# Triangular-block inversion of the RWKV chain spread over 128 partitions, with elementwise work moved from GpSimd to VectorE

A Trainium2 kernel in Tile, reviewed for correctness before it was run.

## The reference

~~~python
import jax, jax.numpy as jnp
from jax import lax
import numpy as np
D_MODEL = 1024
BATCH = 1
SEQ = 2048
DEPTH = 1
DEC_BATCH = 1
DEC_SEQ = 512
PAST_LEN = 128
D_MIX = D_MODEL
D_RWKV = D_MIX // 2
D_ATTN = D_MIX - D_RWKV
RWKV_HEAD = 64
N_RWKV_HEADS = D_RWKV // RWKV_HEAD
ATTN_HEAD = 64
N_ATTN_HEADS = D_ATTN // ATTN_HEAD
DECAY_LORA = 64
ICLR_LORA = 64
RWKV_COLS = 4 * D_RWKV + DECAY_LORA + ICLR_LORA
ATTN_COLS = 4 * D_ATTN
D_IN = RWKV_COLS + ATTN_COLS
N_DIR = 2
GRID_W = 64
NA_ROWS = 8
NA_COLS = 16
RMS_EPS = 1e-6
LNX_EPS = 64e-5
kernel_name = 'hybrid_rwkv7_natten2d_encoder'
def rms_norm(x, g):
    xf = x.astype(jnp.float32)
    return xf * lax.rsqrt(jnp.mean(xf * xf, -1, keepdims=True) + RMS_EPS) * g.astype(jnp.float32)
def centred_shift(u, mu):
    prev = jnp.pad(u[:, :-1], ((0, 0), (1, 0), (0, 0)))
    nxt = jnp.pad(u[:, 1:], ((0, 0), (0, 1), (0, 0)))
    return u + mu * (0.5 * (prev + nxt) - u)
def to_scan(u):
    u = jnp.stack([u[0], jnp.flip(u[1], 1)])
    return jnp.moveaxis(u, 2, 0)
def rwkv7_step(S, inp):
    r_t, w_t, k_t, v_t, kk_t, kka_t = inp
    s_kk = jnp.einsum('zbhvk,zbhk->zbhv', S, kk_t)
    S = S * w_t[..., None, :] - s_kk[..., :, None] * kka_t[..., None, :] + v_t[..., :, None] * k_t[..., None, :]
    return S, jnp.einsum('zbhvk,zbhk->zbhv', S, r_t)
def rwkv7_bidir(zr, shift_mu, w0, w_up, a0, a_up, k_k, k_a, r_k, lnx_g, lnx_b):
    f32 = jnp.float32
    B, T, _ = zr.shape
    H, N = N_RWKV_HEADS, RWKV_HEAD
    zr = centred_shift(zr.astype(f32), shift_mu.astype(f32))
    r, k, v, gate = (zr[..., i * D_RWKV:(i + 1) * D_RWKV] for i in range(4))
    w_dn = jnp.tanh(zr[..., 4 * D_RWKV:4 * D_RWKV + DECAY_LORA])
    a_dn = zr[..., 4 * D_RWKV + DECAY_LORA:]
    w_log = -jax.nn.softplus(-(w0.astype(f32)[:, None, None, :]
                               + jnp.einsum('btl,zlc->zbtc', w_dn, w_up.astype(f32)))) - 0.5
    decay = jnp.exp(-jnp.exp(w_log))
    a = jax.nn.sigmoid(a0.astype(f32)[:, None, None, :]
                       + jnp.einsum('btl,zlc->zbtc', a_dn, a_up.astype(f32)))
    heads = lambda u: u.reshape(u.shape[:-1] + (H, N))
    kk = heads(k * k_k.astype(f32))
    kk = kk / jnp.maximum(jnp.sqrt(jnp.sum(kk * kk, -1, keepdims=True)), 1e-12)
    k_dir = heads(k[None] * (1.0 + (a - 1.0) * k_a.astype(f32)))
    r_h, v_h = heads(r), heads(v)
    a_h = heads(a)
    xs = (to_scan(jnp.stack([r_h, r_h])), to_scan(heads(decay)), to_scan(k_dir),
          to_scan(jnp.stack([v_h, v_h])), to_scan(jnp.stack([kk, kk])), to_scan(kk[None] * a_h))
    S0 = jnp.zeros((N_DIR, B, H, N, N), f32)
    _, y = lax.scan(rwkv7_step, S0, xs)
    y = jnp.moveaxis(y, 0, 2)
    y = y[0] + jnp.flip(y[1], 1)
    mu = jnp.mean(y, -1, keepdims=True)
    var = jnp.mean(jnp.square(y - mu), -1, keepdims=True)
    yn = ((y - mu) * lax.rsqrt(var + LNX_EPS)).reshape(B, T, D_RWKV)
    yn = yn * lnx_g.astype(f32) + lnx_b.astype(f32)
    bonus = jnp.sum(r_h[None] * k_dir * r_k.astype(f32), -1, keepdims=True).sum(0) * v_h
    return (yn + bonus.reshape(B, T, D_RWKV)) * jax.nn.silu(gate)
def neighbourhood_attention(q, k, v, rpb):
    f32 = jnp.float32
    B, T, H, Dh = q.shape
    rows = T // GRID_W
    kh = min(NA_ROWS, rows)
    grid = lambda u: u.reshape(B, rows, GRID_W, H, Dh)
    qg, kg, vg = grid(q), grid(k), grid(v)
    row = jnp.arange(rows)
    row_idx = jnp.clip(row - kh // 2, 0, rows - kh)[:, None] + jnp.arange(kh)[None, :]
    k_blk = kg[:, row_idx]
    v_blk = vg[:, row_idx]
    col = jnp.arange(GRID_W)
    col_start = jnp.clip(col - NA_COLS // 2, 0, GRID_W - NA_COLS)
    in_win = (col[None, :] >= col_start[:, None]) & (col[None, :] < col_start[:, None] + NA_COLS)
    dc_idx = jnp.clip(col[None, :] - col[:, None] + NA_COLS - 1, 0, 2 * NA_COLS - 2)
    dr_idx = row_idx - row[:, None] + NA_ROWS - 1
    bias = rpb.astype(f32)[:, :, dc_idx][:, dr_idx]
    bias = bias.transpose(1, 0, 3, 2, 4)
    scale = Dh ** -0.5
    s = jnp.einsum('brqhd,brkwhd->brhqkw', qg, k_blk).astype(f32) * scale + bias
    s = jnp.where(in_win[:, None, :], s, -jnp.inf)
    p = jax.nn.softmax(s.reshape(B, rows, H, GRID_W, kh * GRID_W), axis=-1).reshape(s.shape)
    o = jnp.einsum('brhqkw,brkwhd->brqhd', p.astype(v_blk.dtype), v_blk)
    return o.reshape(B, T, H, Dh)
def attn_branch(za, q_norm_g, k_norm_g, rpb):
    f32 = jnp.float32
    B, T, _ = za.shape
    q, k, v, gate = (za[..., i * D_ATTN:(i + 1) * D_ATTN].astype(f32) for i in range(4))
    heads = lambda u: u.reshape(B, T, N_ATTN_HEADS, ATTN_HEAD)
    q = rms_norm(heads(q), q_norm_g)
    k = rms_norm(heads(k), k_norm_g)
    o = neighbourhood_attention(q, k, heads(v), rpb)
    return o.reshape(B, T, D_ATTN) * jax.nn.silu(gate)
def mixer_layer(x, norm_g, w_in, shift_mu, w0, w_up, a0, a_up, k_k, k_a, r_k,
                lnx_g, lnx_b, q_norm_g, k_norm_g, rpb, w_out):
    h = rms_norm(x, norm_g).astype(x.dtype)
    z = jnp.einsum('btd,de->bte', h, w_in)
    y_r = rwkv7_bidir(z[..., :RWKV_COLS], shift_mu, w0, w_up, a0, a_up, k_k, k_a, r_k, lnx_g, lnx_b)
    y_a = attn_branch(z[..., RWKV_COLS:], q_norm_g, k_norm_g, rpb)
    mixed = jnp.concatenate([y_r, y_a], -1).astype(x.dtype)
    return x + jnp.einsum('bte,ed->btd', mixed, w_out)
def run_trunk(x, norm_g, w_in, shift_mu, w0, w_up, a0, a_up, k_k, k_a, r_k,
              lnx_g, lnx_b, q_norm_g, k_norm_g, rpb, w_out):
    for l in range(DEPTH):
        x = mixer_layer(x, norm_g[l], w_in[l], shift_mu[l], w0[l], w_up[l], a0[l], a_up[l],
                        k_k[l], k_a[l], r_k[l], lnx_g[l], lnx_b[l], q_norm_g[l], k_norm_g[l],
                        rpb[l], w_out[l])
    return x
def setup_inputs(seed: int = 0) -> dict:
    key = jax.random.key(seed)
    ks = jax.random.split(key, 20)
    nrm = jax.random.normal
    return {
        'x_prompt': nrm(ks[0], (BATCH, SEQ, D_MODEL), jnp.float32),
        'x_sample': nrm(ks[1], (DEC_BATCH, DEC_SEQ, D_MODEL), jnp.float32),
        'norm_g': 1.0 + 0.02 * nrm(ks[2], (DEPTH, D_MODEL), jnp.float32),
        'w_in': nrm(ks[3], (DEPTH, D_MODEL, D_IN), jnp.float32) * D_MODEL ** -0.5,
        'shift_mu': jax.random.uniform(ks[4], (DEPTH, RWKV_COLS), jnp.float32),
        'w0': jax.random.uniform(ks[5], (DEPTH, N_DIR, D_RWKV), jnp.float32, minval=-6.0, maxval=0.0),
        'w_up': 0.1 * nrm(ks[6], (DEPTH, N_DIR, DECAY_LORA, D_RWKV), jnp.float32),
        'a0': 0.5 * nrm(ks[7], (DEPTH, N_DIR, D_RWKV), jnp.float32),
        'a_up': 0.1 * nrm(ks[8], (DEPTH, N_DIR, ICLR_LORA, D_RWKV), jnp.float32),
        'k_k': 0.85 + 0.05 * nrm(ks[9], (DEPTH, D_RWKV), jnp.float32),
        'k_a': 1.0 + 0.05 * nrm(ks[10], (DEPTH, D_RWKV), jnp.float32),
        'r_k': 0.1 * nrm(ks[11], (DEPTH, N_RWKV_HEADS, RWKV_HEAD), jnp.float32),
        'lnx_g': 1.0 + 0.02 * nrm(ks[12], (DEPTH, D_RWKV), jnp.float32),
        'lnx_b': 0.02 * nrm(ks[13], (DEPTH, D_RWKV), jnp.float32),
        'q_norm_g': 1.0 + 0.02 * nrm(ks[14], (DEPTH, ATTN_HEAD), jnp.float32),
        'k_norm_g': 1.0 + 0.02 * nrm(ks[15], (DEPTH, ATTN_HEAD), jnp.float32),
        'rpb': 0.1 * nrm(ks[16], (DEPTH, N_ATTN_HEADS, 2 * NA_ROWS - 1, 2 * NA_COLS - 1), jnp.float32),
        'w_out': nrm(ks[17], (DEPTH, D_MIX, D_MODEL), jnp.float32) * D_MIX ** -0.5,
    }
def reference(x_prompt, x_sample, norm_g, w_in, shift_mu, w0, w_up, a0, a_up, k_k, k_a, r_k,
              lnx_g, lnx_b, q_norm_g, k_norm_g, rpb, w_out):
    y_prompt = run_trunk(x_prompt, norm_g, w_in, shift_mu, w0, w_up, a0, a_up, k_k, k_a, r_k,
                         lnx_g, lnx_b, q_norm_g, k_norm_g, rpb, w_out)
    y_sample = run_trunk(x_sample, norm_g, w_in, shift_mu, w0, w_up, a0, a_up, k_k, k_a, r_k,
                         lnx_g, lnx_b, q_norm_g, k_norm_g, rpb, w_out)
    return (y_prompt, y_sample)
_first_inputs = setup_inputs
def setup_inputs(seed=0):
    import zlib
    import numpy as np
    out = dict(_first_inputs(seed))
    spreads = {}
    factors = {'norm_g': 4.494,
     'w_up': 5.245,
     'k_k': 3.699,
     'k_a': 3.041,
     'lnx_g': 8.0,
     'lnx_b': 8.0,
     'q_norm_g': 8.0,
     'k_norm_g': 8.0,
     'rpb': 8.0}
    for name, (base, spread) in spreads.items():
        noise = np.random.default_rng([zlib.crc32(name.encode()), seed]).standard_normal(out[name].shape)
        drawn = base * np.exp(spread * noise) if base else spread * noise
        out[name] = __import__('jax').numpy.asarray(drawn.astype(out[name].dtype))
    for name, factor in factors.items():
        out[name] = (out[name] * factor).astype(out[name].dtype)
    return out
_narrow_inputs = setup_inputs
def setup_inputs(seed=0):
    out = dict(_narrow_inputs(seed))
    wider = {'k_k': 12.0, 'lnx_g': 12.0, 'lnx_b': 12.0, 'q_norm_g': 3.64, 'k_norm_g': 3.88, 'rpb': 5.42}
    for name, times in wider.items():
        mean = out[name].mean()
        out[name] = (mean + times * (out[name] - mean)).astype(out[name].dtype)
    return out
_drawn_inputs = setup_inputs
def setup_inputs(seed=0):
    import zlib
    import numpy as np
    out = dict(_drawn_inputs(seed))
    spreads = {}
    factors = {}
    for name, (base, spread) in spreads.items():
        noise = np.random.default_rng([zlib.crc32(name.encode()), seed]).standard_normal(out[name].shape)
        drawn = base * np.exp(spread * noise) if base else spread * noise
        out[name] = __import__('jax').numpy.asarray(drawn.astype(out[name].dtype))
    for name, factor in factors.items():
        out[name] = (out[name] * factor).astype(out[name].dtype)
    return out
~~~

## The kernel before

This version passed the check below.

Parts that the change does not touch are left out, as marked.

~~~python
import collections
import sys
import types
import numpy as np
import concourse.bass as bass
import concourse.tile as tile
from concourse import mybir
F32 = mybir.dt.float32
F32R = mybir.dt.float32r
F16 = mybir.dt.float16
BF16 = mybir.dt.bfloat16
I32 = mybir.dt.int32
AF = mybir.ActivationFunctionType
ALU = mybir.AluOpType
AX = mybir.AxisListType
PSUM = bass.MemoryType.PSUM
DRAM = bass.MemoryType.DRAM
NTOK = 2560
NTILE = 20
HALF_C = 0.5 * float(np.exp(-0.5))
NEG = -1.0e30
IN_NAMES = [
# ... lines 23 to 61 left out
def layouts(inp):
# ... lines 63 to 75 left out
    res = {
# ... lines 77 to 83 left out
        "gq": np.tile(a["q_norm_g"], (128, 1)), "gk": np.tile(a["k_norm_g"], (128, 1)),
# ... lines 85 to 87 left out
        "smask": np.tile(np.concatenate([np.zeros(1), np.ones(64)]).astype(np.float32), (128, 8)),
# ... lines 89 to 92 left out
FULL_BELOW = 0.4
FULL = (128, 128)
LAG = 20.0
class Ref:
# ... lines 97 to 112 left out
    def rearrange(self, pat, **sizes):
        return Ref(self.buf, self.steps + (lambda a: a.rearrange(pat, **sizes),), view_rearrange(self.arr, pat, sizes),
                   self.dt)
    def to_broadcast(self, shape):
        shape = list(shape)
        return Ref(self.buf, self.steps + (lambda a: a.to_broadcast(shape),), np.broadcast_to(self.arr, shape), self.dt)
# ... lines 119 to 161 left out
class Plan:
    ENGINES = ("tensor", "vector", "scalar", "gpsimd", "sync")
    NOTICE = {"tensor": {"tensor": 0.0, "vector": 0.2, "scalar": 0.2, "gpsimd": 0.2, "sync": 0.19},
# ... lines 165 to 172 left out
    def pool(self, bufs=1, **kw):
        return PlanPool(self, self.tc.alloc_tile_pool(bufs=bufs, **kw), kw.get("space") == PSUM, bufs)
    def lay(self, at, *rings):
        for tag, size, count in rings:
            self.rings.setdefault(tag, []).extend((at + i * size, at + (i + 1) * size) for i in range(count))
            at += count * size
        return at
    def tile(self, shape, dt, name, tag=None, rounded=None):
# ... lines 181 to 194 left out
        def make():
            if not self.areas:
                self.area = self.tc.alloc_tile_pool(name="sbuf", bufs=1)
            if (seg, turn) not in self.areas:
                self.areas[seg, turn] = self.area.tile([128, (top - seg) // 4], F32, tag=f"s{seg}", name="sbuf", bufs=1)
# ... lines 200 to 218 left out
    def engine(self, name):
        return PlanEngine(self, name)
    def add(self, eng, call, args, kw):
        out = kw["out"] if "out" in kw else args[0]
        writes = [a for a in (out, kw.get("accum_out")) if isinstance(a, Ref)]
# ... lines 224 to 368 left out
class Array:
    WINDOW = 4096 / 1200.0
    OFFSETS = (0.0, -0.25, -0.5, -0.75)
    HOLD, RISE = 0.33, 0.75
    SWITCH = 0.095
# ... lines 374 to 399 left out
    def run(self, start, op):
# ... lines 401 to 414 left out
        for c in self.clocks:
            c[2] += max(0.0, min(start + lost + cost, c[1] + self.WINDOW) - start - lost) * (fast if c[0] else slow)
        return lost + cost
    def choose(self, ready, start):
        modes = [m for m in ready if ready[m]]
        first = min(modes, key=lambda m: ready[m][0])
        if FULL in modes and first != FULL and self.wants_full(start):
            return FULL
# ... lines 423 to 433 left out
LINES = {}
# ... lines 435 to 438 left out
class Op:
    __slots__ = ("line", "form", "port", "n", "eng", "call", "args", "kw", "cost", "boost", "prio", "deps", "users", "left", "start", "end",
                 "done", "lane", "turn", "tail")
    def __init__(self, n, eng, call, args, kw, cost, boost):
        self.n, self.eng, self.call, self.args, self.kw, self.cost, self.boost = n, eng, call, args, kw, cost, boost
        self.deps, self.users, self.left, self.end, self.done = set(), [], 0, None, False
    def transfer(self):
        refs = [a for a in self.args if isinstance(a, Ref)]
        run = min([4096] + [a.run() for a in refs])
        return refs[0].arr.nbytes / run * (0.006 + 0.0000485 * run) / 16 + (0.17 if any(a.shape[0] == 64 for a in refs) else 0.0)
    def issue(self, nc):
        real = lambda a: a.real() if isinstance(a, Ref) else a
        at_line(self.line)(getattr(getattr(nc, self.eng), self.call), [real(a) for a in self.args],
                           {k: real(v) for k, v in self.kw.items()})
class PlanEngine:
    def __init__(self, plan, name):
        self.plan, self.name = plan, name
    def __getattr__(self, call):
        return lambda *args, **kw: self.plan.add(self.name, call, args, kw)
class PlanPool:
    def __init__(self, plan, pool, psum, bufs):
        self.plan, self.pool, self.psum, self.bufs, self.turns = plan, pool, psum, bufs, {}
    def tile(self, shape, dt, name, tag=None, bufs=None):
        tag, bufs = tag or name, bufs or self.bufs
        turn = self.turns.setdefault(tag, [])
        b = Buf(lambda: self.pool.tile(shape, dt, tag=tag, name=name, bufs=bufs), shape, dt, self.psum,
                turn[-bufs:][:1] if len(turn) >= bufs else ())
        turn.append(b)
        return b
    def ring(self, shape, dt, ring, turn):
        return self.tile(shape, dt, f"b{ring[turn % len(ring)]}", bufs=1)
    def release(self):
        self.pool.release()
def memory(plan):
    KB = 1024
    lay = plan.lay
    at = lay(0, ("idt", 512, 1), ("bkt", 512, 1), ("wsm", 288, 1), ("mut", 96, 1), ("hmu", 96, 1), ("omu", 96, 1),
             *[(t, 32, 1) for t in ("ngt", "ang", "kkt", "vsc", "w0t", "a0t", "kat", "rkt", "lgt", "lbt", "sgt", "oka")])
    at = lay(at, *[(t, 32, 2) for t in ("wpam", "wpgs", "wsam", "wsgs", "sums")], ("m", 32, 4))
    end = lay(at, *[(t, 32, 2) for t in ("ss", "rsrx", "rstx", "waam", "wags", "hs")], ("wam", 32, 3),
              *[(t, 32, 1) for t in ("gm", "g8", "rsrg", "rstg")], *[(t, 64, 2) for t in ("ssq", "rsrn", "rstn")])
    end = max(end, lay(at, ("rs", 256, 1), ("gt", 32, 6),
                       *[(t, 32, 2) for t in ("mean", "var", "rsrf", "rstf")]))
    K = end
    X = K + 40 * KB
    A = X + 80 * KB
    lay(K, ("kT", 40 * KB, 1))
    lay(X, *[(f"x{i}{b}", 8 * KB, 1) for b in (4, 0, 1, 2, 3) for i in "hl"])
    ub = A + 70 * KB
    end = ub + 6 * 2080
    plan.cuts += [X, X + 8 * KB, X + 16 * KB, X + 24 * KB, A, A + 4 * KB, A + 8 * KB, A + 12 * KB, A + 16 * KB,
                  A + 50 * KB, A + 54 * KB, A + 58 * KB, ub, end]
    lay(A, ("xt", 4 * KB, 8), ("z", 4 * KB, 2), ("jk", 2 * KB, 1), ("w256", 8 * KB, 1), ("wah", 4 * KB, 2),
        ("zh", 4 * KB, 1), ("wal", 4 * KB, 2), ("w256", 8 * KB, 1), ("gz", KB, 3), ("gain", 256, 1), ("gkt", 256, 1),
        ("idh", 256, 1))
    lay(A + 16 * KB, ("w128s", 4 * KB, 2), ("wsh", 2 * KB, 2), ("wsl", 2 * KB, 2))
    lay(end, ("sq", KB, 2))
    lay(A, ("bt", 4 * KB, 3), ("q", 4 * KB, 2), ("v", 2 * KB, 5), ("pe", 2 * KB, 2),
        ("w128", 4 * KB, 1), ("pe", 2 * KB, 2), ("o", 2 * KB, 2), ("sg", 2 * KB, 1), ("ph", KB, 3), ("pl", KB, 3),
        ("wph", 2 * KB, 2), ("wpl", 2 * KB, 2), ("sm", 2 * KB, 4), ("ub", 2080, 6))
    lay(K, ("SC", 4 * KB, 7), ("AT", 2 * KB, 4), ("X", 4 * KB, 1))
    lay(A, ("lw0", 2 * KB, 1), ("lw1", 2 * KB, 1), ("uph0", KB, 1), ("upl0", KB, 1), ("uph1", KB, 1), ("upl1", KB, 1),
        ("rt", 2 * KB, 2), ("kt", 2 * KB, 2), ("smt", 2080, 1), ("s2", 2080, 1), ("Em", 2080, 1), ("E", 2080, 1),
        ("tha", 2 * KB, 1), ("AK", 2 * KB, 2), ("mkt", KB, 1), ("st", 512, 2), ("rkb", 512, 2),
        ("QR", 2 * KB, 5), ("bs", 2 * KB, 1), ("tmp", KB, 1), ("zs0", 512, 2), ("zs1", 512, 2))
    lay(A + 50 * KB, ("wrh", 2 * KB, 2), ("wrl", 2 * KB, 2), ("AT", 2 * KB, 1), ("QR", 2 * KB, 1))
    lay(end, ("fy", 2 * KB, 1))
    lay(X, ("xx", 4 * KB, 4), ("wrh", 2 * KB, 2), ("wrl", 2 * KB, 2), ("UV", 2 * KB, 6), ("yt", 2 * KB, 3),
        ("QR", 2 * KB, 5), ("AT", 2 * KB, 4), ("SC", 4 * KB, 3), ("qrz", 2 * KB, 2), ("rd", 4 * KB, 1))
    lay(A, ("wl", 2 * KB, 4), ("ml", 2 * KB, 4))
def encoder_layer(tc, x, wr, wa, wo, ng, mu, up, w0, a0, kk, ka, rk, lg, lb, gq, gk,
                  b_top, b_mid, b_bot, b_smp, ident, mask, sgn, smask, blk, y):
    plan = Plan(tc)
    T, V, S, G, D = (plan.engine(e) for e in Plan.ENGINES)
    biases = [b_top, b_mid, b_mid, b_bot, b_smp]
    dr = plan.pool(name="dr", bufs=1, space=DRAM)
    ps = plan.pool(name="ps", bufs=1, space=PSUM)
    banks = {"a": (0, 1, 5, 6), "g": (5, 6), "x": (2, 3, 4), "inv": (7,), "rw": (5, 6), "sh": (5, 6), "sc": (0, 1), "pt": (2, 3, 4),
             "p0": (2, 3), "acc": (5, 6), "z": (0, 1), "in": (2, 3, 4), "insh": (2, 3, 4), "last": (5, 6), "out": (2, 3, 4, 5)}
    turns = collections.Counter()
    def bank(kind, shape=(128, 512), dt=F32):
        ring = banks[kind]
        turns[ring] += 1
        return ps.tile(list(shape), dt, f"b{ring[turns[ring] % len(ring)]}")
    tile = plan.tile
    memory(plan)
# ... lines 525 to 544 left out
    ang = tile([128, 8], F32, name="ang")
    V.scalar_tensor_tensor(out=ang, in0=ngt, scalar=-1.0, in1=ngt, op0=ALU.mult, op1=ALU.max)
    hmu = tile([128, 17], F32, name="hmu")
    omu = tile([128, 17], F32, name="omu")
    V.tensor_scalar(out=hmu, in0=mut, scalar1=0.5, scalar2=None, op0=ALU.mult)
    V.tensor_scalar(out=omu, in0=mut, scalar1=-1.0, scalar2=1.0, op0=ALU.mult, op1=ALU.add)
    def dram(shape, name, dt=F32):
        return dr.tile(shape, dt, name=name)
# ... lines 553 to 555 left out
    vtok = [[dram([512, 128], f"vtok{p}_{b}") for b in range(5)] for p in range(4)]
    ssd = [[dram([2, 8, 2, 64], f"ssd{p}_{b}") for b in range(5)] for p in range(4)]
    qtd = [[dram([128, 8, 128], f"qtd{b}_{j}", F16) for j in range(4)] for b in range(5)]
    vad = dram([NTOK, 2, 512], "vad", F16)
# ... lines 560 to 563 left out
    def rsqrt(v, n, tag):
        r = tile([128, n], F32, tag="rsr" + tag, name="rsq_r")
        t = tile([128, n], F32, tag="rst" + tag, name="rsq_t")
        V.tensor_scalar(out=r[:].bitcast(I32), in0=v[:].bitcast(I32), scalar1=1, scalar2=-1,
                        op0=ALU.logical_shift_right, op1=ALU.bitwise_xor)
        V.tensor_scalar(out=r[:].bitcast(I32), in0=r[:].bitcast(I32), scalar1=0x5F3759E0, scalar2=None, op0=ALU.add)
        for _ in range(3):
            V.scalar_tensor_tensor(out=t, in0=r, scalar=-0.5, in1=r, op0=ALU.mult, op1=ALU.mult)
            V.tensor_tensor(out=t, in0=t, in1=v, op=ALU.mult)
            V.scalar_tensor_tensor(out=r, in0=t, scalar=1.5, in1=r, op0=ALU.add, op1=ALU.mult)
        return r
    def natural(ap):
        return ap.rearrange("p (r t c) -> p t r c", t=4, c=16)
    def tiled(ap):
        return ap.rearrange("p (t r c) -> p t r c", t=4, c=16)
    def wprep(src, n, tag, m1=None, w=None):
# ... lines 580 to 749 left out
    for b in range(5):
        x_block(b)
        if b == 1:
            first.append(attn_weights(*groups[1]))
        for i, W in enumerate(first):
            attn_block(W, b - i)
    attn_block(first[1], 4)
    later = list(range(5, 17))
    for g in groups[2:]:
        W = attn_weights(*g)
# ... lines 760 to 772 left out
    def rwkv_group(gi, hi, lo):
        return {"gi": gi, "p": (gi - 1) // 4, "part": "krvg"[(gi - 1) % 4] if gi else "l", "hi": hi, "lo": lo,
                "m1": wsm[:, gi]}
    def rwkv_block(take, W, b, xhb, xlb):
        pa = bank(take)
        n = 0
        for wt, xx in (("lo", xhb), ("hi", xlb), ("hi", xhb)):
            for k in range(8):
                T.matmul(pa, W[wt][:, k], xx[k], start=n == 0, stop=n == 23)
                n += 1
        ub = tile([128, 514], F32, tag="ub", name="ub")
        S.activation(out=natural(ub[:, 1:513]), in_=tiled(pa[:]), func=AF.Copy, scale=W["m1"][:, 3:4])
        last = W.pop("last", None)
        if last is None:
            G.memset(ub[:, 0:1], 0.0)
        else:
            G.tensor_copy(ub[:, 0:1], last[:, 512:513])
            G.tensor_copy(last[:, 513:514], ub[:, 1:2])
            shifted(take, W, b - 1, last)
        if b < 3:
            W["last"] = ub
        else:
            G.memset(ub[:, 513:514], 0.0)
            shifted(take, W, b, ub)
    def shifted(take, W, b, ub):
        gi, p, part = W["gi"], W["p"], W["part"]
        temp = lambda shape, name: tile(shape, F32, tag="sm", name=name)
        sm = temp([128, 512], "sm")
        G.tensor_tensor(out=sm, in0=ub[:, 0:512], in1=ub[:, 2:514], op=ALU.add)
        z = temp([128, 512], "zz")
        S.activation(out=z, in_=ub[:, 1:513], func=AF.Copy, scale=omu[:, gi:gi + 1])
        V.scalar_tensor_tensor(out=z, in0=sm, scalar=hmu[:, gi:gi + 1], in1=z, op0=ALU.mult, op1=ALU.add)
        if part == "l":
            S.activation(out=z[0:64], in_=z[0:64], func=AF.Tanh)
            hi = sm[:].bitcast(F32R)
            S.copy(out=hi, in_=z)
            V.tensor_tensor(out=z[:].bitcast(F32R), in0=z, in1=sm, op=ALU.subtract)
            for i in range(2):
                D.dma_start(zl[b][i, 0], sm[64 * i:64 * i + 64])
                D.dma_start(zl[b][i, 1], z[64 * i:64 * i + 64])
        elif part == "k":
            D.dma_start(zrk[p][b][1], z)
            k2 = temp([128, 512], "k2")
            S.activation(out=k2, in_=z, func=AF.Square, scale=kkt[:, p:p + 1])
            pq = bank({"rw": "sh", "in": "insh"}[take])
            T.matmul(pq[0:2], bkt[:, 0:65:64], k2, start=True, stop=True)
            for d in range(2):
                dst = temp([2, 512], "s2")[:].rearrange("p (c s) -> p c s", s=64)
                S.copy(out=dst[:, :, ::-1] if d else dst, in_=pq[0:2].rearrange("p (c s) -> p c s", s=64))
                D.dma_start(ssd[p][b][d].rearrange("c h t -> h c t"), dst)
        elif part == "r":
            D.dma_start(zrk[p][b][0], z)
        elif part == "v":
            D.dma_start(zvg[p][b][0], z)
            pt = bank({"rw": "sh", "in": "insh"}[take])
            for j in range(4):
                T.transpose(pt[:, j * 128:(j + 1) * 128], z[:, j * 128:(j + 1) * 128], idt)
            vt = temp([128, 4, 128], "vt2")
            S.copy(out=vt[:].rearrange("p j d -> p (j d)"), in_=pt)
            D.dma_start(vtok[p][b].rearrange("(j s) d -> s j d", s=128), vt)
        else:
            th = temp([128, 512], "gth2")
            S.activation(out=th, in_=z, func=AF.Tanh, scale=0.5)
            V.scalar_tensor_tensor(out=z, in0=th, scalar=1.0, in1=z, op0=ALU.add, op1=ALU.mult)
            D.dma_start(zvg[p][b][1], z)
    BTN, PEN = 5, 3
# ... lines 839 to 907 left out
    for gi in range(5):
        W = rwkv_group(gi, *rwkv_weights(gi))
# ... lines 910 to 949 left out
    def prep(p, d, b, W=G, take="acc"):
        J = {"p": p, "d": d, "b": b, "first": b in ((0, 4), (3, 4))[d]}
# ... lines 952 to 974 left out
        T.matmul(pb, ul[:, 1], lw[1], start=True, stop=False)
        T.matmul(pb, uh[:, 1], lw[1], start=False, stop=True)
        tha = tile([128, 8, 64], F32, tag="tha", name="tha")
        S.activation(out=tha, in_=chunks(pb[:]), func=AF.Tanh, scale=0.5, bias=a0t[:, i:i + 1])
        S.activation(out=s2[:, :, 1:65], in_=s2[:, :, 1:65], func=AF.Copy, bias=1.0)
        Em = tile([128, 8, 65], F32, tag="Em", name="Em")
        flat = Em[:].rearrange("p c s -> p (c s)")
        V.tensor_tensor_scan(flat, smt, s2[:].rearrange("p c s -> p (c s)"), 0.0, ALU.mult, ALU.add)
        E = tile([128, 8, 65], F32, tag="E", name="E")
        S.activation(out=E[:].rearrange("p c s -> p (c s)"), in_=flat, func=AF.Exp, scale=HALF_C)
        S.activation(out=flat, in_=flat, func=AF.Exp, scale=-HALF_C)
        J["g"] = gt = tile([128, 8], F32, tag="gt", name="gt")
        G.tensor_copy(gt, Em[:, :, 64])
        half = lambda shape, tag: tile([128, 4] + shape, F32, tag=tag, name=tag)
        kd = kt
        J["QR"], J["SC"], J["AT"] = {}, {}, {}
        AK = {}
        if d == 0:
            at_q, at_a, at_k, at_r = Em[:, :, 0:64], E[:, :, 1:65], E[:, :, 1:65], Em[:, :, 1:65]
        else:
            at_q, at_a, at_k, at_r = E[:, :, 64:0:-1], Em[:, :, 63::-1], Em[:, :, 0:64], E[:, :, 0:64]
        halves = [(c // 4, slice(c, c + 4)) for c in ((0, 4), (4, 0))[d]]
        for i, cs in halves:
            QR, A = J["QR"][i], AK[i] = half([2, 64], "QR"), half([2, 64], "AK")
            S.activation(out=QR[:, :, 0], in_=kt[:, cs, ::-1] if d else kt[:, cs], func=AF.Copy, scale=kkt[:, p:p + 1])
            V.scalar_tensor_tensor(out=A[:, :, 0], in0=tha[:, cs, ::-1] if d else tha[:, cs], scalar=1.0,
                                   in1=QR[:, :, 0], op0=ALU.add, op1=ALU.mult)
        S.activation(out=tha, in_=tha, func=AF.Identity, scale=kat[:, p:p + 1], bias=oka[:, p:p + 1])
        W.tensor_tensor(out=kd, in0=kt, in1=tha, op=ALU.mult)
        for i, cs in halves:
            QR, A = J["QR"][i], AK[i]
            W.tensor_tensor(out=QR[:, :, 0], in0=QR[:, :, 0], in1=at_q[:, cs], op=ALU.mult)
            W.tensor_tensor(out=A[:, :, 0], in0=A[:, :, 0], in1=at_a[:, cs], op=ALU.mult)
            W.tensor_tensor(out=A[:, :, 1], in0=kd[:, cs], in1=at_k[:, cs], op=ALU.mult)
            W.tensor_tensor(out=QR[:, :, 1], in0=rt[:, cs], in1=at_r[:, cs], op=ALU.mult)
        W.tensor_tensor(out=rt, in0=rt, in1=kd, op=ALU.mult)
        D.dma_start(bd[p][b][d], rt[:].rearrange("p c s -> p (c s)"))
        both = lambda ap: ap.rearrange("p a s -> p (a s)")
        for i, cs in halves:
            QR, A = J["QR"][i], AK[i]
            SC = J["SC"][i] = half([2, 128], "SC")
            pas = [bank(take) for _ in range(2)]
            for h in range(2):
                S.copy(out=qrz[h][64 * h:64 * h + 64], in_=QR[64 * h:64 * h + 64].rearrange("p c a s -> p c (a s)"))
            for u in range(4):
                for z, pa in zip(qrz, pas):
                    T.matmul(pa[:, u * 128:(u + 1) * 128], both(A[:, u]), z[:, u], start=True, stop=True)
            for h, pa in enumerate(pas):
                V.tensor_tensor(out=SC[:, :, h], in0=pa[:].rearrange("p (u t) -> p u t", t=128),
                                in1=mkt[:, d, None, :].to_broadcast([128, 4, 128]), op=ALU.mult)
            AT = J["AT"][i] = half([128], "AT")
            pt = bank(take)
            for u in range(4):
                T.transpose(pt[:, u * 128:(u + 1) * 128], both(A[:, u]), idt)
            S.activation(out=AT[:].rearrange("p c d -> p (c d)"), in_=pt, func=AF.Copy, scale=sgt)
        return J
    def inverse(jobs):
        p = jobs[0]["p"]
        ad = dr.tile([64, 1024], F32, tag="ad", name="ad", bufs=2)
        units = lambda ap: ap.rearrange("p c h t -> p (c h) t")
        for d, J in enumerate(jobs):
            dst = ad[32 * d:32 * d + 32].rearrange("(u k) (s t) -> k s u t", k=2, t=32)
            for i, SC in J["SC"].items():
                for k in range(2):
                    l0 = 32 * k
                    D.dma_start(dst[k][:, 8 * i:8 * i + 8], units(SC[l0:l0 + 32])[:, :, l0:l0 + 32])
        X = tile([128, 32, 32], F32, tag="X", name="X")
        M, X = X[0:64], X[64:128]
        D.dma_start(M.rearrange("p s t -> p (s t)"), ad)
        rs = tile([64, 2, 32], F32, tag="rs", name="rs")
        rm, rs = rs[:, 0], rs[:, 1]
        for d, J in enumerate(jobs):
            D.dma_start(rm[32 * d:32 * d + 32], ssd[p][J["b"]][d].rearrange("c h (k t) -> (c h k) t", t=32))
        V.tensor_scalar(out=rm, in0=rm, scalar1=1e-24, scalar2=2.0, op0=ALU.max, op1=ALU.mult)
        V.reciprocal(rs, rm)
        V.tensor_scalar(out=rm, in0=rs, scalar1=-1.0, scalar2=None, op0=ALU.mult)
        tmp = tile([64, 256], F32, tag="tmp", name="tmp")
        bc = lambda ap, n, m: ap.to_broadcast([64, n, m])
        V.tensor_tensor(out=M, in0=M, in1=bc(rm[:, None, :], 32, 32), op=ALU.mult)
        for i in range(1, 31):
            n = 31 - i
            prod = tmp[:, 0:n * i].rearrange("p (s t) -> p s t", t=n)
            V.tensor_tensor(out=prod, in0=bc(M[:, 0:i, i:i + 1], i, n), in1=bc(M[:, i:i + 1, i + 1:32], i, n), op=ALU.mult)
            V.tensor_tensor(out=M[:, 0:i, i + 1:32], in0=M[:, 0:i, i + 1:32], in1=prod, op=ALU.add)
        G.memset(M.rearrange("p s t -> p (s t)")[:, 0:1024:33], 1.0)
        V.tensor_tensor(out=M, in0=M, in1=bc(rs[:, :, None], 32, 32), op=ALU.mult)
        S.copy(out=X.rearrange("p t s -> p s t"), in_=M)
        td = dr.tile([2, 64, 1024], F32, tag="td", name="td", bufs=2)
        D.dma_start(td[0], X.rearrange("p s t -> p (s t)"))
        D.dma_start(td[1], M.rearrange("p s t -> p (s t)"))
        for d, J in enumerate(jobs):
            t_ = td[0, 32 * d:32 * d + 32].rearrange("(u k) (s t) -> k s u t", k=2, t=32)
            tt = td[1, 32 * d:32 * d + 32].rearrange("(u k) (s t) -> k s u t", k=2, t=32)
            SU = {i: units(SC[:]) for i, SC in J["SC"].items()}
            for i, t in SU.items():
                D.dma_start(t[0:32, :, 0:32], tt[0][:, 8 * i:8 * i + 8])
                D.dma_start(t[32:64, :, 32:64], tt[1][:, 8 * i:8 * i + 8])
            bs = tile([64, 16, 32], F32, tag="bs", name="bs")
            t11 = bs[0:32]
            D.dma_start(t11, t_[0])
            pb = bank("inv")
            for u in range(16):
                T.matmul(pb[32:64, 32 * u:32 * u + 32], SU[u // 8][0:32, u % 8, 32:64], t11[:, u], start=True, stop=True)
            S.activation(out=bs[32:64].rearrange("p u t -> p (u t)"), in_=pb[32:64], func=AF.Copy, scale=-1.0)
            pb = bank("inv")
            for u in range(16):
                T.matmul(pb[0:32, 32 * u:32 * u + 32], bs[32:64, u], SU[u // 8][32:64, u % 8, 32:64],
                         start=True, stop=True)
            J["UV"] = {}
            src = vtok[p][J["b"]].rearrange("(c s) d -> s c d", s=64)
            for i, t in SU.items():
                S.copy(out=t[0:32, :, 32:64], in_=pb[0:32, 256 * i:256 * i + 256].rearrange("p (u t) -> p u t", t=32))
                UV = J["UV"][i] = tile([128, 4, 128], F32, tag="UV", name="UV")
                G.memset(UV[0:64], 0.0)
                D.dma_start(UV[64:128], src[:, 4 * i:4 * i + 4])
    def chain_chunk(J, c, yt):
        d, gt = J["d"], J["g"]
        QR, SC, AT, UV = (J[k][c // 4] for k in ("QR", "SC", "AT", "UV"))
        last_of_job = c == (7 if d == 0 else 0)
        S0 = None if J["first"] and c == (0 if d == 0 else 7) else state[d]
        halves = ((slice(0, 64), slice(0, 64)), (slice(64, 128), slice(64, 128)))
        if d == 1 and S0 is not None and c == 7:
            S.activation(out=S0, in_=S0, func=AF.Copy, scale=gt[:, 7:8])
        gcol = c if d == 0 else c - 1
        pz = bank("z")
        pu = pz[:, 128:320]
        if S0 is not None:
            T.matmul(pz[:, 0:128], QR[:, c % 4].rearrange("p a s -> p (a s)"), S0, start=True, stop=False)
        for h in range(2):
            l0 = 64 * h
# ... lines 1105 to 1107 left out
        zs = zss[d][zturn[d]]
        S.copy(out=zs[0:64], in_=pz[0:64, 0:128])
        for h in range(2):
            l0 = 64 * h
            T.matmul(pu[0:64, l0:l0 + 64], SC[:, c % 4, h, 0:64], zs[:, l0:l0 + 64], start=True, stop=True)
        S.copy(out=UV[0:64, c % 4], in_=pu[0:64, 0:128])
        for h in range(2):
            l0 = 64 * h
# ... lines 1116 to 1120 left out
        S1 = sts[d]
        scale = not (d == 1 and last_of_job)
        if S0 is not None and scale:
            S.activation(out=S0, in_=S0, func=AF.Copy, scale=gt[:, gcol:gcol + 1])
        for l, q in halves:
            src, by = pu[l, 128:192], gt[l, gcol:gcol + 1]
            if S0 is None and scale:
                V.tensor_scalar(out=S1[l, q], in0=src, scalar1=by, scalar2=None, op0=ALU.mult)
            elif S0 is None:
                V.tensor_copy(S1[l, q], src)
            elif scale:
                V.scalar_tensor_tensor(out=S1[l, q], in0=src, scalar=by, in1=S0[l, q], op0=ALU.mult, op1=ALU.add)
            else:
                V.tensor_tensor(out=S1[l, q], in0=src, in1=S0[l, q], op=ALU.add)
        state[d] = S1
        r0, y0 = 64 * (c % 2), (c // 2) * 128
        S.copy(out=yt[r0:r0 + 64, y0:y0 + 128], in_=pz[64:128, 0:128])
    def finish_job(J, t, E):
        p, b = J["p"], J["b"]
        if (p, b) not in ydone:
            ydone.add((p, b))
            D.dma_start(yd[p][b], t)
            return
        rd = tile([128, 2, 512], F32, tag="rd", name="rd")
        D.dma_start(rd, bd[p][b].rearrange("d p s -> p d s"))
        V.tensor_tensor(out=rd[:, 0], in0=rd[:, 0], in1=rd[:, 1], op=ALU.add)
        pb = bank("inv")
        if p not in rkb:
            rkb[p] = tile([128, 128], F32, tag="rkb", name="rkb")
            V.tensor_scalar(out=rkb[p], in0=bkt, scalar1=rkt[:, p:p + 1], scalar2=None, op0=ALU.mult)
        T.matmul(pb, rkb[p], rd[:, 0], start=True, stop=True)
        vt, gt = rd[:, 1], rd[:, 0]
        D.dma_start(vt, zvg[p][b][0])
        D.dma_start(gt, zvg[p][b][1])
        V.tensor_tensor(out=vt, in0=pb, in1=vt, op=ALU.mult)
        y1 = tile([128, 512], F32, tag="fy", name="fy")
        D.dma_start(y1, yd[p][b])
        E.tensor_tensor(out=t, in0=t, in1=y1, op=ALU.add)
        t3 = t[:].rearrange("p (g e) -> p g e", e=64)
        mean = tile([128, 8], F32, tag="mean", name="mean")
        V.tensor_reduce(out=mean, in_=t3, op=ALU.add, axis=AX.X)
        V.tensor_scalar(out=mean, in0=mean, scalar1=1.0 / 64, scalar2=None, op0=ALU.mult)
        E.tensor_tensor(out=t3, in0=t3, in1=mean[:, :, None].to_broadcast([128, 8, 64]), op=ALU.subtract)
        sq = y1
        S.activation(out=sq, in_=t, func=AF.Square)
        var = tile([128, 8], F32, tag="var", name="var")
        V.tensor_reduce(out=var, in_=sq[:].rearrange("p (g e) -> p g e", e=64), op=ALU.add, axis=AX.X)
        V.tensor_scalar(out=var, in0=var, scalar1=1.0 / 64, scalar2=64e-5, op0=ALU.mult, op1=ALU.add)
        rs = rsqrt(var, 8, "f")
        E.tensor_tensor(out=t3, in0=t3, in1=rs[:, :, None].to_broadcast([128, 8, 64]), op=ALU.mult)
        pt = bank("inv")
        for j in range(4):
            T.transpose(pt[:, j * 128:(j + 1) * 128], t[:, j * 128:(j + 1) * 128], idt)
        yn = sq
        S.activation(out=yn, in_=pt, func=AF.Identity, scale=lgt[:, p:p + 1], bias=lbt[:, p:p + 1])
        E.tensor_tensor(out=yn, in0=yn, in1=vt, op=ALU.add)
        E.tensor_tensor(out=tiled(vt), in0=natural(yn[:]), in1=natural(gt), op=ALU.mult)
        D.dma_start(mixd[b][:, :, 7 if p == 3 else p].rearrange("j c t -> c j t"), vt.rearrange("c (j t) -> c j t", t=128))
    N = len(steps)
    J = {}
    VD = {0: (1,)}
    def do_prep(n):
        if n < N:
            p, bs = steps[n]
            J[n] = [prep(p, d, bs[d], (V if d in VD.get(n, ()) else G), "acc" if n else "p0") for d in range(2)]
    def do_inverse(n):
        if n < N:
            inverse(J[n])
    feeds = [(p, b) for p in range(1, 4) for b in (4, 0, 1, 2, 3)]
    Wp = {}
    def feed(n):
        if n >= len(feeds):
            return
        p, b = feeds[n]
        if p not in Wp:
            Wp[p] = []
            for gi in range(1 + 4 * p, 5 + 4 * p):
                hl = [tile([128, 8, 128], F16, tag=t, name=t) for t in ("wrh", "wrl")]
                for i in range(2):
                    D.dma_start(hl[i], wsd[gi][i])
                Wp[p].append(rwkv_group(gi, *hl))
        xx = []
        for i in range(2):
            for k in (0, 4):
                t = tile([128, 4, 512], F16, tag="xx", name="xx")
                D.dma_start(t, xd[b][i][:, k:k + 4])
# ... lines 1207 to 1210 left out
    def out_weights(ks, e):
        spots = ["wrh"] * 4 + ["wrl"] * 4 + ["ub"] * 6 if len(ks) > 1 else ["wl", "wl"]
        ws = {}
        for k in ks:
            w = tile([128, 512], F32, tag="sm", name="wst")
            D.dma_start(w, wo[:, (0, 1, 2, 4, 5, 6, 7, 3)[k], e * 512:(e + 1) * 512])
            hi, lo = (tile([128, 512], F32R, tag=spots.pop(0), name="wo") for _ in range(2))
            S.copy(out=hi, in_=w)
            V.tensor_tensor(out=lo, in0=w, in1=hi.bitcast(F32), op=ALU.subtract)
            ws[k] = (hi, lo)
        return ws
    def products(pa, groups, ws):
        todo = [(m, ws[k][w]) for mh, ml, k in groups for m, w in ((ml, 0), (mh, 1), (mh, 0))]
        for j, (m, w) in enumerate(todo):
            T.matmul(pa, m, w, start=j == 0, stop=j == len(todo) - 1)
    def out_tile(i, e, ws, take, n):
        ec = slice(e * 512, e * 512 + 512)
        m, mh = (tile([128, n, 128], F32, tag="xx", name=nm, rounded=True) for nm in ("mm", "mh"))
        D.dma_start(m, mixd[i // 4][i % 4][:, 0:n])
        mh, ml = mh[:].bitcast(F32R), m[:].bitcast(F32R)
        S.copy(out=mh, in_=m)
        V.tensor_tensor(out=ml, in0=m, in1=mh.bitcast(F32), op=ALU.subtract)
        groups = [(mh[:, k], ml[:, k], k) for k in range(n)]
        xt = tile([128, 512], F32, tag="sm", name="xr")
        D.dma_start(xt, x[i][:, ec])
        pa = bank(take)
        products(pa, groups, ws)
        V.tensor_tensor(out=xt, in0=pa, in1=xt, op=ALU.add)
        D.dma_start((part if n < 8 else y)[i][:, ec], xt)
    def out_last(i, es, ws):
# ... lines 1241 to 1245 left out
        mh, ml = m[:, 1:2].bitcast(F32R), m[:, 2:3].bitcast(F32R)
        S.copy(out=mh[:, 0], in_=m[:, 0])
        V.tensor_tensor(out=ml[:, 0], in0=m[:, 0], in1=m[:, 1], op=ALU.subtract)
        for e in es:
            pa = bank("last")
            products(pa, [(mh[:, 0], ml[:, 0], 7)], ws[e])
            ec = slice(e * 512, e * 512 + 512)
            V.tensor_tensor(out=t[:, ec], in0=pa, in1=t[:, ec], op=ALU.add)
        D.dma_start(y[i][:, 0:w], t[:, 0:w])
    late = [i for b in (0, 3) for i in range(4 * b, 4 * b + 4)]
    soon = [i for b in (4, 1, 2) for i in range(4 * b, 4 * b + 4)]
    units = [(0, i) for i in soon + late] + [(1, i) for i in late]
    ow = {}
    def out_ahead(count, take):
        for _ in range(count):
            if not units:
                return
            e, i = units.pop(0)
            if e not in ow:
                ow[e] = out_weights(range(7), e)
            out_tile(i, e, ow[e], take, 7)
    def do_chain(n):
        ys = [tile([128, 512], F32, tag="yt", name="yt") for _ in range(2)]
        for c in range(8):
            chain_chunk(J[n][0], c, ys[0])
            chain_chunk(J[n][1], 7 - c, ys[1])
        return ys
    do_prep(0)
    do_inverse(0)
    feed(0)
    do_prep(1)
    for n in range(N):
        ys = do_chain(n)
        do_inverse(n + 1)
        for d in range(2):
            finish_job(J[n][d], ys[d], V if n == N - 1 else G)
        do_prep(n + 2)
        feed(n + 1)
        if n >= 13:
            out_ahead(9, "in" if n < 17 else "out")
    out_ahead(len(units), "out")
    for e in range(2):
        ow[e].update(out_weights([7], e))
    for i in soon:
        out_tile(i, 1, ow[1], "out", 8)
    for i in soon:
        out_last(i, (0,), ow)
    for i in late:
        out_last(i, (0, 1), ow)
    plan.run()
    for pool in (ps, dr):
        pool.release()
    plan.release()
def kernel(**inputs):
    import concourse.bacc as bacc
    from concourse.bass_utils import run_bass_kernel_spmd
    host = layouts(inputs)
    nc = bacc.Bacc("TRN2", target_bir_lowering=False, num_devices=1)
    arrays, args = {}, []
    for name in IN_NAMES:
        arrays[f"in_{name}_dram"] = host[name]
        args.append(nc.dram_tensor(f"in_{name}_dram", host[name].shape, mybir.dt.from_np(host[name].dtype),
                                   kind="ExternalInput").ap())
    args.append(nc.dram_tensor("out_0_dram", (NTILE, 128, 1024), F32, kind="ExternalOutput").ap())
    with tile.TileContext(nc) as tc:
# ... lines 1311 to 1317 left out
~~~

## The change

The inversion of the 32x32 triangular blocks used only 64 partitions. The change splits the rows of each block by parity, even rows on partitions 0 to 63 and odd rows on 64 to 127, and keeps an untouched scaled copy `L` on both halves to supply the pivot row, so each elimination step works on about half as many elements per partition. The inverse goes back through two DRAM tiles, `tm` in natural order and `tx` transposed with rows grouped by parity, and the PSUM evacuation restores the row order. Freed VectorE time then takes over the elementwise work of `prep`, `finish_job` and the fed `shifted` blocks from GpSimd.

~~~diff
--- before.py
+++ after.py
@@ -476,9 +476,9 @@
              *[(t, 32, 1) for t in ("ngt", "ang", "kkt", "vsc", "w0t", "a0t", "kat", "rkt", "lgt", "lbt", "sgt", "oka")])
     at = lay(at, *[(t, 32, 2) for t in ("wpam", "wpgs", "wsam", "wsgs", "sums")], ("m", 32, 4))
     end = lay(at, *[(t, 32, 2) for t in ("ss", "rsrx", "rstx", "waam", "wags", "hs")], ("wam", 32, 3),
               *[(t, 32, 1) for t in ("gm", "g8", "rsrg", "rstg")], *[(t, 64, 2) for t in ("ssq", "rsrn", "rstn")])
-    end = max(end, lay(at, ("rs", 256, 1), ("gt", 32, 6),
+    end = max(end, lay(at, ("rs", 384, 1), ("gt", 32, 6),
                        *[(t, 32, 2) for t in ("mean", "var", "rsrf", "rstf")]))
     K = end
     X = K + 40 * KB
     A = X + 80 * KB
@@ -499,9 +499,9 @@
     lay(K, ("SC", 4 * KB, 7), ("AT", 2 * KB, 4), ("X", 4 * KB, 1))
     lay(A, ("lw0", 2 * KB, 1), ("lw1", 2 * KB, 1), ("uph0", KB, 1), ("upl0", KB, 1), ("uph1", KB, 1), ("upl1", KB, 1),
         ("rt", 2 * KB, 2), ("kt", 2 * KB, 2), ("smt", 2080, 1), ("s2", 2080, 1), ("Em", 2080, 1), ("E", 2080, 1),
         ("tha", 2 * KB, 1), ("AK", 2 * KB, 2), ("mkt", KB, 1), ("st", 512, 2), ("rkb", 512, 2),
-        ("QR", 2 * KB, 5), ("bs", 2 * KB, 1), ("tmp", KB, 1), ("zs0", 512, 2), ("zs1", 512, 2))
+        ("QR", 2 * KB, 5), ("bs", 2 * KB, 1), ("M", 2 * KB, 1), ("zs0", 512, 2), ("zs1", 512, 2))
     lay(A + 50 * KB, ("wrh", 2 * KB, 2), ("wrl", 2 * KB, 2), ("AT", 2 * KB, 1), ("QR", 2 * KB, 1))
     lay(end, ("fy", 2 * KB, 1))
     lay(X, ("xx", 4 * KB, 4), ("wrh", 2 * KB, 2), ("wrl", 2 * KB, 2), ("UV", 2 * KB, 6), ("yt", 2 * KB, 3),
         ("QR", 2 * KB, 5), ("AT", 2 * KB, 4), ("SC", 4 * KB, 3), ("qrz", 2 * KB, 2), ("rd", 4 * KB, 1))
@@ -797,9 +797,9 @@
     def shifted(take, W, b, ub):
         gi, p, part = W["gi"], W["p"], W["part"]
         temp = lambda shape, name: tile(shape, F32, tag="sm", name=name)
         sm = temp([128, 512], "sm")
-        G.tensor_tensor(out=sm, in0=ub[:, 0:512], in1=ub[:, 2:514], op=ALU.add)
+        (V if take == "in" else G).tensor_tensor(out=sm, in0=ub[:, 0:512], in1=ub[:, 2:514], op=ALU.add)
         z = temp([128, 512], "zz")
         S.activation(out=z, in_=ub[:, 1:513], func=AF.Copy, scale=omu[:, gi:gi + 1])
         V.scalar_tensor_tensor(out=z, in0=sm, scalar=hmu[:, gi:gi + 1], in1=z, op0=ALU.mult, op1=ALU.add)
         if part == "l":
@@ -1037,46 +1037,60 @@
             for i, SC in J["SC"].items():
                 for k in range(2):
                     l0 = 32 * k
                     D.dma_start(dst[k][:, 8 * i:8 * i + 8], units(SC[l0:l0 + 32])[:, :, l0:l0 + 32])
-        X = tile([128, 32, 32], F32, tag="X", name="X")
-        M, X = X[0:64], X[64:128]
-        D.dma_start(M.rearrange("p s t -> p (s t)"), ad)
-        rs = tile([64, 2, 32], F32, tag="rs", name="rs")
-        rm, rs = rs[:, 0], rs[:, 1]
+        L = tile([128, 32, 32], F32, tag="X", name="L")
+        M = tile([128, 16, 32], F32, tag="M", name="M")
+        rows = lambda ap: ap.rearrange("u (a q t) -> q u a t", q=2, t=32)
+        half = (slice(0, 64), slice(64, 128))
+        for q, l in enumerate(half):
+            D.dma_start(L[l].rearrange("p s t -> p (s t)"), ad)
+            D.dma_start(M[l], rows(ad)[q])
+        rs = tile([128, 3, 32], F32, tag="rs", name="rs")
         for d, J in enumerate(jobs):
-            D.dma_start(rm[32 * d:32 * d + 32], ssd[p][J["b"]][d].rearrange("c h (k t) -> (c h k) t", t=32))
-        V.tensor_scalar(out=rm, in0=rm, scalar1=1e-24, scalar2=2.0, op0=ALU.max, op1=ALU.mult)
-        V.reciprocal(rs, rm)
-        V.tensor_scalar(out=rm, in0=rs, scalar1=-1.0, scalar2=None, op0=ALU.mult)
-        tmp = tile([64, 256], F32, tag="tmp", name="tmp")
-        bc = lambda ap, n, m: ap.to_broadcast([64, n, m])
-        V.tensor_tensor(out=M, in0=M, in1=bc(rm[:, None, :], 32, 32), op=ALU.mult)
+            D.dma_start(rs[32 * d:32 * d + 32, 0], ssd[p][J["b"]][d].rearrange("c h (k t) -> (c h k) t", t=32))
+        V.tensor_scalar(out=rs[0:64, 0], in0=rs[0:64, 0], scalar1=1e-24, scalar2=2.0, op0=ALU.max, op1=ALU.mult)
+        V.reciprocal(rs[0:64, 1], rs[0:64, 0])
+        V.tensor_scalar(out=rs[0:64, 0], in0=rs[0:64, 1], scalar1=-1.0, scalar2=None, op0=ALU.mult)
+        S.copy(out=rs[64:128, 0], in_=rs[0:64, 0])
+        for q, l in enumerate(half):
+            S.copy(out=rs[l, 2, 0:16], in_=rs[0:64, 1, q::2])
+        rm, rs = rs[:, 0], rs[:, 2, 0:16]
+        tmp = tile([128, 256], F32, tag="bs", name="tmp")
+        bc = lambda ap, n, m: ap.to_broadcast([128, n, m])
+        V.tensor_tensor(out=M, in0=M, in1=bc(rm[:, None, :], 16, 32), op=ALU.mult)
+        V.tensor_tensor(out=L, in0=L, in1=bc(rm[:, None, :], 32, 32), op=ALU.mult)
         for i in range(1, 31):
-            n = 31 - i
-            prod = tmp[:, 0:n * i].rearrange("p (s t) -> p s t", t=n)
-            V.tensor_tensor(out=prod, in0=bc(M[:, 0:i, i:i + 1], i, n), in1=bc(M[:, i:i + 1, i + 1:32], i, n), op=ALU.mult)
-            V.tensor_tensor(out=M[:, 0:i, i + 1:32], in0=M[:, 0:i, i + 1:32], in1=prod, op=ALU.add)
-        G.memset(M.rearrange("p s t -> p (s t)")[:, 0:1024:33], 1.0)
-        V.tensor_tensor(out=M, in0=M, in1=bc(rs[:, :, None], 32, 32), op=ALU.mult)
-        S.copy(out=X.rearrange("p t s -> p s t"), in_=M)
-        td = dr.tile([2, 64, 1024], F32, tag="td", name="td", bufs=2)
-        D.dma_start(td[0], X.rearrange("p s t -> p (s t)"))
-        D.dma_start(td[1], M.rearrange("p s t -> p (s t)"))
+            n, r = 31 - i, (i + 1) // 2
+            prod = tmp[:, 0:n * r].rearrange("p (s t) -> p s t", t=n)
+            V.tensor_tensor(out=prod, in0=bc(M[:, 0:r, i:i + 1], r, n), in1=bc(L[:, i:i + 1, i + 1:32], r, n), op=ALU.mult)
+            V.tensor_tensor(out=M[:, 0:r, i + 1:32], in0=M[:, 0:r, i + 1:32], in1=prod, op=ALU.add)
+        for q, l in enumerate(half):
+            G.memset(M[l].rearrange("p s t -> p (s t)")[:, q:512:34], 1.0)
+        V.tensor_tensor(out=M, in0=M, in1=bc(rs[:, :, None], 16, 32), op=ALU.mult)
+        X = L[:].rearrange("p s t -> p (s t)")[:, 0:512]
+        S.copy(out=X.rearrange("p (t a) -> p a t", a=16), in_=M)
+        tm = dr.tile([64, 1024], F32, tag="tm", name="tm", bufs=2)
+        tx = dr.tile([128, 512], F32, tag="tx", name="tx", bufs=2)
+        D.dma_start(tx, X)
+        for q, l in enumerate(half):
+            D.dma_start(rows(tm)[q], M[l])
         for d, J in enumerate(jobs):
-            t_ = td[0, 32 * d:32 * d + 32].rearrange("(u k) (s t) -> k s u t", k=2, t=32)
-            tt = td[1, 32 * d:32 * d + 32].rearrange("(u k) (s t) -> k s u t", k=2, t=32)
+            tt = tm[32 * d:32 * d + 32].rearrange("(u k) (s t) -> k s u t", k=2, t=32)
             SU = {i: units(SC[:]) for i, SC in J["SC"].items()}
             for i, t in SU.items():
                 D.dma_start(t[0:32, :, 0:32], tt[0][:, 8 * i:8 * i + 8])
                 D.dma_start(t[32:64, :, 32:64], tt[1][:, 8 * i:8 * i + 8])
             bs = tile([64, 16, 32], F32, tag="bs", name="bs")
             t11 = bs[0:32]
-            D.dma_start(t11, t_[0])
+            for q in range(2):
+                D.dma_start(t11[:, :, 16 * q:16 * q + 16],
+                            tx[64 * q + 32 * d:64 * q + 32 * d + 32].rearrange("(u k) (t a) -> k t u a", k=2, a=16)[0])
             pb = bank("inv")
             for u in range(16):
                 T.matmul(pb[32:64, 32 * u:32 * u + 32], SU[u // 8][0:32, u % 8, 32:64], t11[:, u], start=True, stop=True)
-            S.activation(out=bs[32:64].rearrange("p u t -> p (u t)"), in_=pb[32:64], func=AF.Copy, scale=-1.0)
+            S.activation(out=bs[32:64].rearrange("p u (a q) -> p u a q", q=2),
+                         in_=pb[32:64].rearrange("p (u q a) -> p u a q", q=2, a=16), func=AF.Copy, scale=-1.0)
             pb = bank("inv")
             for u in range(16):
                 T.matmul(pb[0:32, 32 * u:32 * u + 32], bs[32:64, u], SU[u // 8][32:64, u % 8, 32:64],
                          start=True, stop=True)
@@ -1181,9 +1195,9 @@
     VD = {0: (1,)}
     def do_prep(n):
         if n < N:
             p, bs = steps[n]
-            J[n] = [prep(p, d, bs[d], (V if d in VD.get(n, ()) else G), "acc" if n else "p0") for d in range(2)]
+            J[n] = [prep(p, d, bs[d], V, "acc" if n else "p0") for d in range(2)]
     def do_inverse(n):
         if n < N:
             inverse(J[n])
     feeds = [(p, b) for p in range(1, 4) for b in (4, 0, 1, 2, 3)]
@@ -1277,9 +1291,9 @@
     for n in range(N):
         ys = do_chain(n)
         do_inverse(n + 1)
         for d in range(2):
-            finish_job(J[n][d], ys[d], V if n == N - 1 else G)
+            finish_job(J[n][d], ys[d], V)
         do_prep(n + 2)
         feed(n + 1)
         if n >= 13:
             out_ahead(9, "in" if n < 17 else "out")
~~~

## The check

The check is the build for the chip, then a run in the instruction-level simulator with its race detector on. The run must end, and the outputs must be finite and agree with the reference within bounds. The ways it can end:

A. it passes
B. a data race: two accesses to the same memory (SBUF, PSUM or DRAM) that nothing orders, a PSUM bank conflict among them
C. a semaphore race: a wait that different increments can meet, or an increment or clear that is not ordered with a wait and can change what the wait sees
D. deadlock or hang: instructions wait on each other for ever, whether the build finds the cycle, the simulator stops, or the run times out
E. NaN or inf turns up in an output or on the way
F. wrong values: finite, but they differ from the reference by more than the check allows
G. a read of memory that was never written or still holds another tile's data, or an access out of bounds
H. the build refuses the kernel: no space, an operand or instruction that the hardware rules do not allow, or a check of the builder such as low-precision accumulation
I. the chip stops the program with an error

## The review, before the run

**Elimination.** The old step i updated rows 0 to i-1 with row i. Row i itself changes only in steps after i, so at step i it still holds its scaled original. Reading it from `L[:, i:i + 1, i + 1:32]` is therefore equivalent. The multipliers `M[:, 0:r, i:i + 1]` still come from the updated matrix.

With `r = (i + 1) // 2`, even i covers exactly the rows below i on both halves. For odd i the upper half also touches a = r-1, which is row i. It adds M[i,i] * L[i, i+1:], so the diagonal must be zero.

This is the place that deserves the least trust, because the old elimination steps never read the diagonal and `mask` is built in lines not shown. The recurrence applies kk_t to the state before step t, so the Q columns need a strict mask. For the K rows nothing later repairs a non-strict one. A strict mask for the A rows is the natural construction, and 0 times a finite value is harmless.

**Parity maps.**
- `rows(ad)[q]` puts row 2a+q at `M[64q+u, a]`.
- The diagonal sits at 32a + 2a + q, which is `q:512:34`. Both values of q give 16 elements, and the last index for q=1 is 511.
- Row scales `rs[0:64, 1, q::2]` give 16 values for rows 2a+q.
- `tx` holds (t a), so `t11` column 16q+a is row 2a+q. Both q DMAs together fill all 32 columns.
- The first product is thus permuted in its output columns only. `"p (u q a) -> p u a q"` into `"p u (a q) -> p u a q"` puts it back before the second product.
- `tm` is row-natural, so `tt` keeps its old meaning.

**Uninitialised reads.** `rs[:, 0]` is written on 0:64 by DMA and VectorE, and on 64:128 by `S.copy`. `rs[:, 2, 0:16]` is written on both halves. The unwritten parts, `rs[64:128, 1]` and columns 16:32 of plane 2, are never read. The tuple assignment that rebinds `rs` evaluates both views first.

**Space.**
- `rs` needs 3*32*4 = 384 bytes. The second small layout grows from 704 to 832 bytes, still under the first one's 992, so `K` does not move.
- Replacing `tmp` by `M` takes the layout at `A` from 49280 to 50304 bytes, under the 51200 where `A + 50 * KB` begins.
- `gt` now overlays `wam`, `gm`, `g8` and `rsrg`. The old layout already overlaid all of these with chain-phase tags, and they appear to be dead before `do_prep(0)`.

**Reuse.**
- `tmp` shares the single `bs` slot. Its last use is in the loop, before the first `bs` tile in program order. It uses at most 16*8 = 128 of its 256 columns.
- `X` overwrites half of `L` after the last pivot read; this is a WAR on one buffer, which both the plan and Tile track.
- `tm` and `tx` are allocated with `bufs=2` and are consumed inside one `inverse`.
- The two interleaved writes into `tm` are disjoint, like the existing ones into `ad`.

**Operand rules.**
- VectorE inputs `M`, `L`, `rm` and `tmp` all start at partition 0, so the quadrant hazard in the Trainium skill's "VectorE: DVE Perf Modes" does not arise.
- The ScalarE copies from partitions 0:64 to 64:128 follow the old `X` copy.
- The evacuation uses three free dimensions, as `natural`/`tiled` already do on ScalarE.
- The matmuls' PSUM operands and positions are unchanged.

**Engine moves.** The old code already ran `prep` on VectorE for d=1 at n=0 (the reversed views) and `finish_job` on VectorE at the last step. The d=0 views are simpler. The `ub` add is a plain SBUF operation on either engine. Both compute in fp32, and Tile generates the semaphores for whichever engine is named.

**Numerics.** Products and their order are the same. The only additions are the zero terms for odd i.

A 86%, B 2%, C 1%, D 2%, E 1%, F 4%, G 1%, H 3%, I 0%.

Forecast: A.

## The result

The version passed the check. It also gave the right result on a Trainium2 chip.

## Which parts matter

Each of these was run through the same check:

- the change without its part at lines 480 to 480 (from `end = max(end, lay(at, ("rs", 256, 1), ("gt", 32, 6),`) of the kernel before: was refused by the build ("AssertionError: ('rs', [128, 3, 32]) /   line 1288, in encoder_layer: do_inverse(0) /   line 1202, in do_inverse: inverse(J[n])")

## Why

The version passed the check and gave the right result on a Trainium2 chip. What follows explains this from the code; where a slip is described, it was not run unless stated.

**The slot for `rs`.** The tile grew to `rs = tile([128, 3, 32], F32, tag="rs", name="rs")`, which is 3 * 32 * 4 = 384 bytes per partition. The layout grew with it, to `("rs", 384, 1)`. One run settles this part. With the old 256 bytes, the build refused the kernel with `AssertionError: ('rs', [128, 3, 32])` at `do_inverse(0)`. The larger slot costs no space elsewhere: that layout becomes 832 bytes and the `max` still takes the other one, at 992.

**The pivot row.** After the split, row i of a block lives on one partition half only, and the other half needs it too. By the Trainium skill's "VectorE: DVE Perf Modes", each VectorE lane is an independent pipeline, so an instruction over all 128 partitions takes the pivot row from its own partition. `L` supplies the row by being loaded on both halves. It stays valid because the elimination never updates row i before step i, and `L` is scaled by the same `rm` as `M`. Without the line that scales `L`, the pivot rows would be unscaled and the result wrong.

**The row counts.** With `n, r = 31 - i, (i + 1) // 2`, even i covers exactly the rows below i. For odd i, the upper half also touches row i, with `M[i, i]` as its multiplier. That is harmless when the diagonal is zero on arrival; otherwise it adds a multiple of the pivot row to itself. Lines not shown build `mask`. The passing values fit a zero diagonal but do not display it.

**The parity order.** Row 2a+q sits at slot a of half q. Three lines agree on this:
- the diagonal `q:512:34`, since 32a + (2a+q) = 34a + q;
- the scales `rs[0:64, 1, q::2]`;
- the DMA into `t11[:, :, 16 * q:16 * q + 16]`.

The first product therefore comes out with its columns grouped by parity. The ScalarE evacuation puts them back, from `"p (u q a) -> p u a q"` to `"p u (a q) -> p u a q"`. Had that line kept its old form, `bs[32:64]` would have entered the second product permuted, and its output rows would have been wrong without any error.

**Shared storage.** `tmp` takes the single `bs` slot. Its last read is in the elimination loop, ahead of `bs = tile([64, 16, 32], F32, tag="bs", name="bs")` in code order. It needs at most 16 * 8 = 128 of its 256 columns, at i = 15. `X` overwrites half of `L` on ScalarE after VectorE's last pivot read. Both are views of one buffer, so a dependency can be recorded, and the race detector reported nothing.

**Full writes before reads.** `tx` is written whole by `D.dma_start(tx, X)`, and `tm` by the two `rows(tm)[q]` writes. In `rs`, the unwritten regions (plane 1 on partitions 64 to 127, and columns 16 to 31 of plane 2) are never read.

**Engine moves.** `prep` and `finish_job` already ran on VectorE in some cases of the kernel before. The addition in `shifted` reads and writes only SBUF. No run isolates these moves.

**Not settled.** The evidence does not show the mask itself or the dependency tracking inside `Plan`, and it gives no speed.

## On a chip

In general, a simulator pass does not by itself settle what the silicon does; examples of chip behaviour to weigh are the stale same-engine reads and quadrant hangs that the Trainium skill's "VectorE: DVE Perf Modes" describes. Here the result states that a Trainium2 run was also right, which closes that question for the run made. Nothing shown tells how fast either version is.

## The review in hindsight

The forecast was right. The deciding step was the trace of the parity maps, above all "The first product is thus permuted in its output columns only", followed through the evacuation back to natural order before the second product. The other was the count of which rows each step touches, which isolated a new dependence: a zero diagonal for odd i. Naming that as the least trusted place was sound, since the lines that decide it are left out.

The space count was also right. It gave 384 bytes as the need for `rs`, and the run without the layout line was refused for exactly that tile.

There is a small gap. The overlay paragraph lists only what `gt` now covers and says the old layout already overlaid all of it, which is true of that list. But `mean`, `var`, `rsrf` and `rstf` also move by 128 bytes. Counted from the start of the small layout, the old one ended at 704, while `rsrf` and `rstf` now span 704 to 832 and reach `rsrn` at 736 to 864, which the old layout never touched. That overlap went unexamined. The pass shows that it does no harm here.

## What to carry to other kernels

When a tile grows in a hand-laid memory plan, recount its slot in bytes: here the build refused the 384-byte tile in the 256-byte slot. Recount the neighbours that shift with it as well. When rows are dealt out by parity over partition halves, follow one row index through every load, stride, scale and write-back, and find the line that restores the natural order before the next product. Where rounding up a row count makes a step touch one row more, name the value that must then be zero and look for what makes it so.
